# A change to a kernel

A Trainium2 kernel in Tile. Each change is traced through the code before it is run; then its result is given, and at the end why.

## The inputs

From the reference program:

~~~python
D_MODEL = 1024
BATCH = 1
SEQ = 512
DEPTH = 2
RW_HEADS = 8
RW_HEAD = 64
RW_DIM = RW_HEADS * RW_HEAD
RW_LORA_W = 64
RW_LORA_A = 64
RW_LORA_G = 128
RW_SPLITS = [RW_DIM, 2 * RW_DIM, 3 * RW_DIM, 3 * RW_DIM + RW_LORA_W,
             3 * RW_DIM + RW_LORA_W + RW_LORA_A]
SG_GROUPS = 4
SG_CHUNK = 128
SG_GROUP_DIM = 128
SG_DIM = SG_GROUPS * SG_GROUP_DIM
AB_SHIFT_DIM = 3 * RW_DIM + RW_LORA_W + RW_LORA_A + RW_LORA_G
AB_IN_DIM = AB_SHIFT_DIM + 2 * SG_DIM
AB_MIX_DIM = RW_DIM + SG_DIM
MLA_HEADS = 16
MLA_Q_RANK = 256
MLA_KV_RANK = 256
MLA_NOPE = 64
MLA_ROPE = 32
MLA_V = 64
MLA_QK = MLA_NOPE + MLA_ROPE
MLA_IN_DIM = MLA_Q_RANK + MLA_KV_RANK + MLA_ROPE
MLA_MIX_DIM = MLA_HEADS * MLA_V
ROPE_THETA = 10000.0
Q_BLOCK = 128
MEM_LEN = 256
XA_HEADS = 4
XA_HEAD = D_MODEL // XA_HEADS
MOE_GROUPS = 4
MOE_PER_GROUP = 8
MOE_EXPERTS = MOE_GROUPS * MOE_PER_GROUP
MOE_TOPK = 2
MOE_FF = 512
MOE_BLOCK = 128
DN_ALPHA = (2 * DEPTH) ** 0.25
LN_EPS = 1e-5
RMS_EPS = 1e-6
~~~

The reference program's inputs, by name, type and shape:

~~~text
x: float32 [1, 512, 1024]
mem: float32 [1, 256, 1024]
ab_w_in: float32 [1, 1024, 2816]
ab_mu: float32 [1, 1792]
rw_w0: float32 [1, 512]
rw_w2: float32 [1, 64, 512]
rw_a0: float32 [1, 512]
rw_a2: float32 [1, 64, 512]
rw_g2: float32 [1, 128, 512]
rw_k_k: float32 [1, 512]
rw_k_a: float32 [1, 512]
rw_r_k: float32 [1, 8, 64]
rw_gn_g: float32 [1, 512]
rw_gn_b: float32 [1, 512]
sg_ln_g: float32 [1, 4, 128]
sg_ln_b: float32 [1, 4, 128]
sg_ws: float32 [1, 4, 128, 128]
sg_b: float32 [1, 4, 128]
ab_w_out: float32 [1, 1024, 1024]
mla_w_in: float32 [1, 1024, 544]
mla_q_norm: float32 [1, 256]
mla_kv_norm: float32 [1, 256]
mla_wq_b: float32 [1, 256, 1536]
mla_wkv_b: float32 [1, 256, 2048]
mla_w_out: float32 [1, 1024, 1024]
ln1_g: float32 [2, 1024]
ln1_b: float32 [2, 1024]
xa_wq: float32 [2, 1024, 1024]
xa_wkv: float32 [2, 1024, 2048]
xa_wo: float32 [2, 1024, 1024]
ln2_g: float32 [2, 1024]
ln2_b: float32 [2, 1024]
moe_w_group: float32 [2, 1024, 4]
moe_b_group: float32 [2, 4]
moe_w_expert: float32 [2, 1024, 32]
moe_b_expert: float32 [2, 32]
moe_w_gate: float32 [2, 32, 1024, 512]
moe_w_up: float32 [2, 32, 1024, 512]
moe_w_down: float32 [2, 32, 512, 1024]
ln3_g: float32 [2, 1024]
ln3_b: float32 [2, 1024]
~~~

## The kernel

This version passes the check below. Parts that the changes do not touch are left out, as marked.

~~~python
import math
from contextlib import ExitStack, contextmanager
from itertools import islice
import numpy as np
import concourse.bass as bass
import concourse.tile as tile
from concourse import mybir
from concourse.bass import IndirectOffsetOnAxis
F32 = mybir.dt.float32
F32R = mybir.dt.float32r
BF16 = mybir.dt.bfloat16
I32 = mybir.dt.int32
# ... lines 13 to 18 left out
T = 512
NT = T // P
D = 1024
# ... lines 22 to 25 left out
SPAN = 1024
# ... lines 27 to 30 left out
class B:
    def __init__(self, nc, tc, A, out):
        self.nc, self.tc, self.A, self.out = nc, tc, A, out
        self.rings, self.nsplit = [], 4
# ... lines 35 to 50 left out
    def ring(self, st, name, n, at=0):
        p = self.pool(st, name, side="left")
        self.rings[at:at] = [(p, name, n)] * n
        st.callback(self.unring, name)
    def unring(self, name):
        self.rings = [r for r in self.rings if r[1] != name]
    def wtile(self, name="wc", dt=F32):
        p, tag, n = r = self.rings.pop(0)
        if n:
            self.rings.append(r)
        return p.tile([P, 2048], dt, name=name, tag=tag, bufs=n or 1)
    def same_tile(self, name):
        p, tag, n = self.rings[0]
        assert n == 1
        return p.tile([P, 2048], F32, name=name, tag=tag, bufs=1)
    def low(self):
        if isinstance(self.lo_eng, list):
            self.lo_eng.append(self.lo_eng.pop(0))
# ... lines 69 to 80 left out
    def gain(self, pool, n, l, tiles=(None, None)):
        return [self.bcast(pool, self.A[f"{n}_{x}"][l], D, f"ln{x}", t=t) for x, t in zip("gb", tiles)]
# ... lines 83 to 90 left out
    def rsqrt_steps(self, pool, v, n, eps, name, scale=1.0, op1=ALU.add):
# ... lines 92 to 104 left out
        for _ in range(3):
# ... lines 106 to 127 left out
    def layer_norm_steps(self, t, scale, g, b, share=256, src=None):
        V, S_, G_ = self.nc.vector, self.nc.scalar, self.nc.gpsimd
# ... lines 130 to 146 left out
def interleave(*gens):
    gens = [g if isinstance(g, tuple) else (g, 1) for g in gens]
    while gens:
        left = []
        for g, n in gens:
            try:
                for _ in range(n):
                    next(g)
                left.append((g, n))
            except StopIteration:
                pass
        gens = left
# ... lines 159 to 193 left out
def proj_cm(k, sp, w, c0, ncols, xh, xl, n, tag, consume, load=None):
    nc = k.nc
    cb = 0
    while cb * P < ncols:
# ... lines 198 to 212 left out
def proj_tm(k, sp, w, c0, xh, xl, ntok, tag, consume, by_token=False, order=(0, 1), fine=False):
    nc = k.nc
    pieces, ps = [], {}
    def mm(i, c, wh, wl):
        if i not in ps:
            ps[i] = k.psum(tag, name="ptm")
        for kk in range(2):
# ... lines 220 to 222 left out
            mm3(nc, ps[i], lh[:, j, s], ll[:, j, s], wh[:, kk, :], wl[:, kk, :], kc == order[0] * 4, kc == order[1] * 4 + 3)
    for half in order:
        raw = k.wchunk(w[half * 512:(half + 1) * 512, c0:c0 + 512].rearrange("(k p) n -> p k n", p=P),
                       (4, 512), name="wt")
        for q in range(2):
            wh, wl = wsplit(k, sp, raw[:, q * 2:q * 2 + 2, :], 2)
            if by_token:
                pieces.append((half * 2 + q, wh, wl))
# ... lines 231 to 242 left out
def run(gen):
    while True:
# ... lines 245 to 264 left out
def out_proj(k, pool, sp, w, yh, yl, gb, tags="ab", order=(0, 1), route=False, fine=False):
# ... lines 266 to 268 left out
    for half in range(2):
# ... lines 270 to 279 left out
        yield from proj_tm(k, sp, w, half * 512, yh, yl, NT, tags[half], consume, by_token=(half == 1), order=order, fine=fine)
def memory_keys(k, l, pool, place, mh, ml, tag):
# ... lines 282 to 284 left out
    def store(h):
        nc.scalar.dma_start(k.keys[l][:, h], t.pop(h).bitcast(F32))
# ... lines 287 to 297 left out
def memory_kv(k, l, place, sp, tag):
# ... lines 299 to 306 left out
    def store():
        while done:
            h, i, v = done.pop(0)
            for j in range(2):
                nc.sync.dma_start(k.vals[l][:, h:h + 2, j, i], v[j].bitcast(F32).rearrange("p (h d) -> p h d", h=2))
    for half in range(2):
        def consume(i, ps):
# ... lines 314 to 317 left out
            done.append((2 * half, i, v))
        yield from proj_tm(k, sp, A["xa_wkv"][l], D + half * 512, mh, ml, 2, tag, consume)
    store()
def early_keys(k, l, tag):
# ... lines 322 to 327 left out
    for b, _ in enumerate(memory_keys(k, l, None, lambda h: p.tile([P, D], F32R, name=f"kTe{h}", tag=f"last{h % 2}", bufs=1), mh, ml, tag)):
# ... lines 329 to 331 left out
def cross_attention(k, l, rs):
# ... lines 333 to 337 left out
    with ExitStack() as st:
# ... lines 339 to 354 left out
        with ExitStack() as s2:
# ... lines 356 to 371 left out
            def scores(h, i2):
# ... lines 373 to 379 left out
                V.tensor_reduce(mx, ps.rearrange("p (j m) -> p j m", j=2), axis=AX.X, op=ALU.min)
# ... lines 381 to 386 left out
            def values(h):
                pp = [k.psum("b", name=f"ppt{m}") for m in range(2)]
                for i2 in range(2):
                    e, sm = pe.pop((h, i2))
# ... lines 391 to 398 left out
                for m in range(2):
                    t = [pool.tile([P, T], F32R, name=f"pT{m}", tag=n, bufs=2) for n in ("ph", "pl")]
                    split(k, *t, pp[m], V)
                    pT.append(t)
# ... lines 403 to 433 left out
class Router:
    def __init__(self, k, rs, tmp, l, tag):
        self.k, self.tag, self.tmp = k, tag, tmp
        nc, A = k.nc, k.A
        self.p = p = k.pool(rs, f"hs{l}", side="left")
# ... lines 439 to 451 left out
        for n in range(EARLY):
            k.ring(rs, f"ring{l}{n}", 1, at=len(k.rings))
    def copy(self, i):
        return self.p.tile([P, KD, P], F32, name=f"hT{i}", tag=f"last{i % 2}", bufs=1)
# ... lines 456 to 485 left out
    def split(self, i):
        k = self.k
        if i == NT - 1:
            for j, t in enumerate((k.hhi, k.hlo)):
                t.append(self.p.tile([P, D], F32R, name=f"last{j}", tag=f"last{j}", bufs=1))
        k.nc.scalar.copy(k.hhi[i], k.h[:, i])
        k.nc.gpsimd.tensor_tensor(k.hlo[i], k.h[:, i], k.hhi[i].bitcast(F32), op=ALU.subtract)
    def logits(self, i):
        k, nc, V = self.k, self.k.nc, self.k.nc.vector
        pl = k.psum(self.tag, name="plog")
        hT = self.hT.pop(i)
# ... lines 497 to 521 left out
def cvec_layout(parts):
    cols, off = [], 0
    for name, v in parts:
# ... lines 525 to 527 left out
        cols.append(a)
# ... lines 529 to 532 left out
def mix_constants():
# ... lines 534 to 539 left out
    first = [np.tile((np.arange(T) % P != 0), (P, 1)), sel8.reshape(P, -1), p[:, None] <= p[None, :],
# ... lines 541 to 543 left out
    return [np.concatenate([np.asarray(a, np.float32) for a in x], 1) for x in (first, loop)]
MIXA, MIXB = mix_constants()
DECAY = math.exp(-0.5)
def mixer(k):
    nc, tc, A, c = k.nc, k.tc, k.A, k.cst
    V, S_, G_, E = nc.vector, nc.scalar, nc.gpsimd, nc.tensor
# ... lines 550 to 552 left out
    with ExitStack() as st:
# ... lines 554 to 556 left out
        KR = rw.tile([P, 4, 2, T], F32, name="KR")
# ... lines 558 to 568 left out
        with ExitStack() as s1:
# ... lines 570 to 588 left out
            def gates():
                for p in range(4):
                    for t, nm, r in ((vv[:, p], "w0", slice(0, 64)), (Bn[:, p], "a0", slice(64, 128))):
                        ps = k.psum("a", name="plora")
                        E.matmul(ps, wa2[r, p * P:(p + 1) * P], wa[r, :], start=True, stop=True)
                        last = S_.activation(t, ps, AF.Sigmoid, bias=col(nm, p))
                return last
# ... lines 596 to 630 left out
            last = gates()
# ... lines 632 to 634 left out
            for p in range(4):
                if p:
                    next(kgen)
                with tc.issue_after(last.ins):
# ... lines 639 to 641 left out
            def prep():
# ... lines 643 to 687 left out
                for i in range(1, 32):
                    V.tensor_tensor(prod[:, 0:i, 0:i], tr[:, 0:i, 0:i].rearrange("p j c -> p c j"),
                                    dd[:, None, 0:i, i].to_broadcast([P, i, i]), op=ALU.mult)
                    V.tensor_reduce(tr[:, i, 0:i], prod[:, 0:i, 0:i], axis=AX.X, op=ALU.add)
# ... lines 692 to 797 left out
            for n in (2, 2, 2, 2):
                next(fl)
                for _ in range(n):
                    next(pr)
            for _ in range(5):
                next(fl)
                for _ in range(4):
# ... lines 805 to 808 left out
        with ExitStack() as s2:
            k.keep_psums("mixl", a=4, b=4)
            k.ring(k.st, "ringB", 2)
            yp = k.pool(s2, "mxg", side="left")
# ... lines 813 to 823 left out
            def front(q):
                qs = chunk(q)
                F, VT = tl([8, 512], "F", 2), tl([512], "VT", 2)
                X0, X = tl([8, 128], "X0"), tl([8, 128], "X", 2)
                bv = tl([512], "bv", 2, tp)
                st_[q] = (F, VT, X, bv)
# ... lines 830 to 860 left out
                for n in range(2):
# ... lines 862 to 864 left out
                    (S_.copy, V.tensor_copy)[n](X[:, n * 4:n * 4 + 4], px.rearrange("p (u d) -> p u d", d=128))
                    yield
            def back(q):
                qs = chunk(q)
                F, VT, X, bv = st_[q]
                S0 = st_.get("S")
                Q, M = tl([4, 128], "Q", 2), tl([4, 64], "M", 2)
                for n in range(2):
                    pm = k.psum("b", name="pmq")
                    for w in range(2):
                        for j in range(2):
                            u = n * 4 + w * 2 + j
                            E.matmul(pm[64 * j:64 * j + 64, w * 192:w * 192 + 192], X[:, u, 64:128], F[:, u, 0:192], start=True, stop=True)
# ... lines 878 to 883 left out
                if q < NT - 1:
                    pn = k.psum("b", name="pn")
                    for p in range(4):
                        for j in range(2):
                            u, o = 2 * p + j, pn[64 * j:64 * j + 64, p * 64:p * 64 + 64]
                            E.matmul(o, F[:, u, 0:64], X[:, u, 0:64], start=(p == 0), stop=False, skip_group_check=True)
# ... lines 890 to 899 left out
                for p in range(4):
                    for j in range(2):
                        u, r = 2 * p + j, slice(64 * j, 64 * j + 64)
                        E.matmul(py[r, chunk(p)], X[:, u, 0:64], F[:, u, 64:192], start=(p == 0), stop=False, skip_group_check=True)
# ... lines 904 to 914 left out
            def tail(q):
                bv, yc = st_.pop(q)[3], st_.pop(("y", q))
# ... lines 917 to 945 left out
            op = out_proj(k, tp, sp, A["ab_w_out"], y, None, ln, tags="aa", order=(1, 0), fine=True)
            run(front(0))
            for q in range(NT - 1):
                gens = [back(q)]
                if q:
                    gens.append(tail(q - 1))
                gens.append((front(q + 1), 2))
# ... lines 953 to 959 left out
            def place(n, h=0):
                if n == "keys":
                    if not keys:
                        keys.append(rw.tile([P, 4096], F32R, name="mkeys", tag="KR", bufs=1))
# ... lines 964 to 988 left out
def mla(k):
# ... lines 990 to 992 left out
    with ExitStack() as st:
        k.keep_psums("mla", a=4, b=4)
        pool = k.pool(st, "mla")
        rt = pool.tile([P, ROPE.shape[1]], F32, name="rope")
        nc.gpsimd.dma_start(rt, A["rope"])
        qtab = [rt[:, 0:T], rt[:, T:2 * T]]
        cos = rt[:, 2 * T:2 * T + 128].rearrange("p (i c) -> p i c", i=NT)
        sin = rt[:, 2 * T + 128:2 * T + 256].rearrange("p (i c) -> p i c", i=NT)
        maskb = pool.tile([P, P], BF16, name="maskb")
        nc.gpsimd.tensor_copy(maskb, rt[:, 2 * T + 256:2 * T + 384])
# ... lines 1003 to 1011 left out
        def group_weights(hg):
# ... lines 1013 to 1015 left out
            for two, key in ((1, ("v", hg)), (0, hg)):
# ... lines 1017 to 1021 left out
                kvp[key] = hi, lo
        with ExitStack() as s1:
# ... lines 1024 to 1028 left out
            pp = [[k.psum("ab"[j], name="pin") for j in range(2)] for _ in range(NT)]
# ... lines 1030 to 1093 left out
        kE = [[None] * NB for _ in range(2)]
# ... lines 1095 to 1101 left out
        def group(hg):
            if ("v", hg) not in kvp:
                group_weights(hg)
            hi, lo = kvp.pop(("v", hg))
# ... lines 1106 to 1137 left out
        def scores(h, i):
# ... lines 1139 to 1144 left out
            V.tensor_reduce(mx, ps[:, :n], axis=AX.X, op=ALU.min)
# ... lines 1146 to 1154 left out
        def turn(h, i):
            n = (i + 1) * P
            pe, sm = pes.pop((h, i))
# ... lines 1158 to 1163 left out
        def values(h):
# ... lines 1165 to 1168 left out
            po, pT = pos[m], pTs.pop(h)
# ... lines 1170 to 1172 left out
            if j == 1:
                split(k, oh[:, m, :], ol[:, m, :], pos.pop(m))
        units = [(h, i) for h in range(NH) for i in range(NT)]
        prep(0)
        for n in range(len(units) + 5):
            if n < len(units):
                h, i = units[n]
                scores(h, i)
                if i == 1 and h + 1 < NH:
                    prep(h + 1)
            if 1 <= n < len(units) + 1:
                norm(*units[n - 1])
            if 3 <= n < len(units) + 3:
                turn(*units[n - 3])
            if 5 <= n and units[n - 5][1] == NT - 1:
                values(units[n - 5][0])
        s2.close()
        p3 = k.pool(st, "mla3")
        mm = pool.tile([P, 2, 2048], F32R, name="mm", tag="low")
        n = {"keys": 1024, "vh": 512, "vl": 512}
        mem = memory_kv(k, 1, lambda what, h=0: mm[:, int(what == "ml")] if what in ("mh", "ml")
                        else p3.tile([P, n[what]], F32R, name="m" + what, bufs=2), pool, "b")
        end_with(k, out_proj(k, pool, pool, A["mla_w_out"], oh, ol, k.gain(pool, "ln1", 1), tags="aa"), mem, 8, ExitStack())
def rope_tables():
    inv = (np.float32(10000.0) ** (-np.arange(16, dtype=np.float32) / np.float32(16))).astype(np.float32)
    ang = np.arange(T, dtype=np.float32)[:, None] * inv[None, :]
    cos, sin = np.cos(ang), np.sin(ang)
    c2 = np.concatenate([cos, cos], 1)
    s2 = np.concatenate([-sin, sin], 1)
    one = np.ones((T, 64), np.float32)
    even = np.concatenate([one, c2, s2], 1).T
    odd = np.concatenate([c2, s2, one], 1).T
    tm = [a.reshape(NT, P, 32).transpose(1, 0, 2).reshape(P, -1) for a in (c2, s2)]
    p = np.arange(P)
    mask = np.where(p[None, :] <= p[:, None], 0.0, BIG)
    scale = -(96 ** -0.5)
    return np.concatenate([even * scale, odd * scale] + tm + [mask], 1).astype(np.float32)
ROPE = rope_tables()
def mla_in_layout(w):
    return np.concatenate([w[:, :256], w[:, 512:528], w[:, 256:512], w[:, 528:]], -1)
def mla_wq_layout(w):
    w = w.reshape(256, 16, 96)
    nope, pe = w[:, :, :64], w[:, :, 64:]
    sw = np.concatenate([pe[:, :, 16:], pe[:, :, :16]], -1)
    out = np.empty((256, 16, 128), w.dtype)
    out[:, 0::2] = np.concatenate([nope, pe, sw], -1)[:, 0::2]
    out[:, 1::2] = np.concatenate([pe, sw, nope], -1)[:, 1::2]
    return out.reshape(256, 2048)
class WorkTiles:
    PLACES = {"wy": ("yh0", "yh1", "yl0", "yl1"), "wc": ("C",)}
    def __init__(self, k, pool):
        self.pool, self.views = pool, {}
        k.rings += [(pool, n, 0) for n in self.PLACES]
        self.early, self.late = self.scratch("xg", D), self.scratch("xT", D)
        self.get("G", F32R)
    def get(self, name, dt=F32, n=512):
        if name not in self.views:
            for place, names in self.PLACES.items():
                if name in names:
                    t = self.pool.tile([P, 2048], dt, name=place, tag=place, bufs=1)
                    self.views.update((x, t[:, j * 512:(j + 1) * 512]) for j, x in enumerate(names))
                    return self.views[name]
            self.views[name] = self.pool.tile([P, n], dt, name=name, tag=name, bufs=1)
        return self.views[name]
    def scratch(self, name, n):
        t, used = self.pool.tile([P, n], F32, name=name + "s", tag=name, bufs=1), [0]
        def make(shape, dt=F32):
            o, m = used[0], math.prod(shape)
            used[0] += m * mybir.dt.size(dt) // 4
            assert used[0] <= n
            v = t[:, o:used[0]]
            v = v if dt == F32 else v.bitcast(dt)
            if len(shape) == 1:
                return v
            d = "abc"[:len(shape)]
            return v.rearrange(f"p ({' '.join(d)}) -> p {' '.join(d)}", **dict(zip(d, shape)))
        return make
class ExpertWeights:
    def __init__(self, k, l):
        self.k, self.l = k, l
# ... lines 1253 to 1266 stand in the diff
            if e < NE - 2 or half == 0:
                self.ready[key] = k.wchunk(src, (2, D), name=name)
                return
            self.ready[key] = k.wtile(name).rearrange("p (a b) -> p a b", a=2)
            self.last.append((self.ready[key], src))
            if len(self.last) == 2:
                for kk in range(2):
                    for t, x in self.last:
                        k.nc.sync.dma_start(t[:, kk], x[:, kk])
        else:
            w = A["moe_w_gate"] if what == "g" else A["moe_w_up"]
            src = w[l, e, half * 512:(half + 1) * 512, :].rearrange("(k p) f -> p k f", p=P)
            self.ready[key] = k.wchunk(src, (4, FF), name=name)
    def take(self, *key):
# ... lines 1281 to 1288 stand in the diff
    h = k.h
    kept = ("tab", "key", "R", "o32", "val0", "val1")
    first = ("ge", "gr", "sel", "x0e", "x0r", "x1e", "x1r", "ohb", "tm")
    early, late, hot = work.early, work.late, work.scratch("hh", FF)
    def tl(shape, name, dt=F32):
        if name in kept or name in ("rhs0", "rhs1"):
            return (keep if name in kept else pool).tile([P] + list(shape), dt, name=name)
        return (early if name in first else late)(shape, dt)
    V = nc.vector
    L = k.router.L
    gl = L[:, :, 0:4]
    gm = tl([NT], "gm")
    V.tensor_reduce(gm, gl, axis=AX.X, op=ALU.max)
    gmb = gm[:, :, None].to_broadcast([P, NT, 4])
    def flat(t):
        return t.rearrange("p i n -> p (i n)")
    def firsts(x, mb, n, name):
        eq, run = tl([NT, n], name + "e"), tl([NT, n], name + "r")
        V.tensor_tensor(eq, x, mb, op=ALU.is_equal)
        V.tensor_tensor_scan(flat(run), c[f"two{n}"], flat(eq), 0.0, op0=ALU.mult, op1=ALU.add)
        return run
    lim = firsts(gl, gmb, 4, "g")
    V.tensor_scalar(lim, lim, 1.0, 2 * BIG, op0=ALU.is_equal, op1=ALU.mult)
    sel = tl([NT, 4, 8], "sel")
    V.scalar_tensor_tensor(sel, lim[:, :, :, None].to_broadcast([P, NT, 4, 8]), BIG,
                           L[:, :, 4:36].rearrange("p i (g e) -> p i g e", g=4), op0=ALU.subtract, op1=ALU.min)
    sel = sel.rearrange("p i g e -> p i (g e)")
    oo = tl([2, NT, NE], "o32")
    o32 = [oo[:, j] for j in range(2)]
    ohb = tl([NT, NE], "ohb", BF16)
    m = []
    for j in range(2):
        mj = tl([NT], f"m{j}")
        V.tensor_reduce(mj, sel, axis=AX.X, op=ALU.max)
        f = firsts(sel, mj[:, :, None].to_broadcast([P, NT, NE]), NE, f"x{j}")
        if j == 1:
            V.scalar_tensor_tensor(ohb, f, 1.0, o32[0], op0=ALU.is_equal, op1=ALU.add)
        V.tensor_scalar(o32[j], f, 1.0, None, op0=ALU.is_equal)
        if j == 0:
            V.scalar_tensor_tensor(sel, o32[0], -3 * BIG, sel, op0=ALU.mult, op1=ALU.add)
        m.append(mj)
    pr = k.psum("g", name="prank")
    nc.tensor.matmul(pr[:, :(NT + 1) * NE], c["oneb"], c["slotsb"], start=True, stop=False)
    nc.tensor.matmul(pr[:, :NT * NE], c["ltb"], flat(ohb), start=False, stop=False)
    for j in range(NT):
        nc.tensor.matmul(pr[:, (j + 1) * NE:(NT + 1) * NE], c["oneb"], ohb[:, j:j + 1].to_broadcast([P, NT - j, NE]),
                         start=False, stop=(j == NT - 1))
    p3 = pr[:, :(NT + 1) * NE].rearrange("p (i n) -> p i n", n=NE)
    key = tl([2, NT], "key")
    tm = tl([2, NT, NE], "tm")
    V.tensor_tensor(tm.rearrange("p j i n -> p j (i n)"), oo.rearrange("p j i n -> p j (i n)"),
                    pr[:, None, :NT * NE].to_broadcast([P, 2, NT * NE]), op=ALU.mult)
    V.tensor_reduce(key.rearrange("p j i -> p (j i)"), tm.rearrange("p j i n -> p (j i) n"), axis=AX.X, op=ALU.add)
    rt.update(key=key, o32=o32)
    yield
    R = tl([NT + 1, NE], "R")
    V.tensor_tensor(R[:, :NT], p3[:, :NT], c["slot"][:, None, :].to_broadcast([P, NT, NE]), op=ALU.subtract)
    V.tensor_copy(R[:, NT], p3[:, NT])
    rt.update(R=R)
    gs = tl([NT, 4], "gs")
    V.tensor_tensor(gs, gl, gmb, op=ALU.subtract)
    ge = tl([NT, 4], "gx")
    nc.scalar.activation(ge, gs, AF.Exp)
    pg = tl([NT], "pg")
    V.tensor_reduce(pg, ge, axis=AX.X, op=ALU.add)
    V.reciprocal(pg, pg)
    ex = tl([NT], "ex")
    V.tensor_tensor(ex, m[1], m[0], op=ALU.subtract)
    nc.scalar.activation(ex, ex, AF.Exp)
    vals = [tl([NT, 2], f"val{j}") for j in range(2)]
    for j in range(2):
        nc.scalar.copy(vals[j][:, :, 0], c["tokid"])
    gt = [v[:, :, 1] for v in vals]
    V.tensor_scalar(gt[0], ex, 1.0, None, op0=ALU.add)
    V.reciprocal(gt[0], gt[0])
    V.tensor_tensor(gt[0], gt[0], pg, op=ALU.mult)
    V.tensor_tensor(gt[1], gt[0], ex, op=ALU.mult)
    rowoh = hot([NT, P])
    ptb = k.psum("y", name="ptab")
    n = 0
    for j in range(2):
        poh = tl([NT, 16], f"poh{j}")
        V.tensor_reduce(poh, o32[j].rearrange("p i (a b) -> p i a b", b=2), axis=AX.X, op=ALU.add)
# ... lines 1372 to 1374 left out
        V.tensor_reduce(row, tp, axis=AX.X, op=ALU.add)
        V.scalar_tensor_tensor(row, row, -2.0 * SPAN, key[:, j], op0=ALU.mult, op1=ALU.add)
# ... lines 1377 to 1387 left out
    rt.update(tab=tab, vals=vals)
class ExpertRows:
    def __init__(self, k, pool, work, key, first, rows, tab, wts, col):
        self.k, self.pool, self.key, self.first_row, self.rows = k, pool, key, first, rows
        self.tab, self.wts, self.col = tab, wts, col
        self.work = work.get
        self.hidden = lambda: work.get("hh")
        self.ps = {}
    def select(self):
        k, pool, V = self.k, self.pool, self.k.nc.vector
        io, off = self.rows, self.key
        if self.first_row != 0.0:
            off = pool.tile([P, 2, NT], F32, name="koff", tag="koff", bufs=2)
            V.tensor_scalar(off, self.key, self.first_row, None, op0=ALU.subtract)
        self.G = G = self.work("G", F32R).rearrange("p (i n) -> p i n", n=P)
# ... lines 1403 to 1406 left out
    def scatter(self):
        k = self.k
        self.C = self.work("C", F32R)
# ... lines 1410 to 1412 left out
    def gather(self):
        k, nc = self.k, self.k.nc
        self.xg = self.pool.tile([P, D], F32, name="xg", tag="xg", bufs=1)
        for n in range(2):
            s = slice(n * 512, (n + 1) * 512)
            pg = k.psum("t", name="pg")
            for i in range(NT):
                for hv, last in ((k.hhi, False), (k.hlo, True)):
                    nc.tensor.matmul(pg, self.G[:, i, :], hv[i][:, s], start=(i == 0 and not last), stop=(i == NT - 1 and last))
            r = nc.scalar.copy(self.xg[:, s], pg)
        return r
    def turn(self):
        k, nc = self.k, self.k.nc
        self.xT = self.work("xT", n=D).rearrange("p (i n) -> p i n", n=P)
# ... lines 1427 to 1432 left out
    def first(self, what):
        k, nc, col = self.k, self.k.nc, self.col
        M = P // col
        self.ps[what] = ps = k.psum("g", name="p" + what)
        for half in range(2):
            w = [self.wts(j, what, half) for j in range(col)]
            for kk in range(4):
                for j in range(col):
                    nc.tensor.matmul(ps[j * M:(j + 1) * M, :], self.xT[:, half * 4 + kk, j * M:(j + 1) * M],
                                     w[j][:, kk, :], start=(half == 0 and kk == 0), stop=(half == 1 and kk == 3))
        if what == "g":
            self.hh = self.hidden()
            nc.scalar.activation(self.hh, ps, AF.Silu)
        else:
            nc.vector.tensor_mul(self.hh, self.hh, ps)
# ... lines 1448 to 1454 left out
    def second(self):
        k, nc, col = self.k, self.k.nc, self.col
        M = P // col
        py = [k.psum("y", name=f"py{n}") for n in range(2)]
# ... lines 1459 to 1467 left out
        for n in range(2):
            yh, yl = (self.work(f"{x}{n}", F32R) for x in ("yh", "yl"))
            nc.scalar.activation(yh, py[n], AF.Copy, scale=self.tab()[:, 1:2])
            nc.vector.scalar_tensor_tensor(yl, py[n], self.tab()[:, 1:2], yh.bitcast(F32), op0=ALU.mult, op1=ALU.subtract)
            self.y.append((yh, yl))
    def scattered(self, i, n, ps, start):
        yh, yl = self.y[n]
        for y, last in ((yh, False), (yl, True)):
            self.k.nc.tensor.matmul(ps, self.C[:, i * P:(i + 1) * P], y, start=start and not last, stop=last)
    def combine(self, first=0, tags="cccccccc"):
        k = self.k
        for m, tag in enumerate(tags):
            i, n = first + m // 2, m % 2
            s = slice(n * 512, (n + 1) * 512)
            pc = k.psum(tag, name="pc")
            self.scattered(i, n, pc, True)
            k.nc.vector.tensor_add(k.h[:, i, s], k.h[:, i, s], pc)
def overflow(k, pool, work, l, rt):
# ... lines 1486 to 1491 left out
    cnt = rt["R"][:, NT]
# ... lines 1493 to 1502 left out
    R = rt["R"][:, :NT]
# ... lines 1504 to 1507 left out
    V.tensor_scalar(b128, base, 128.0, None, op0=ALU.mult)
    V.tensor_tensor(t, t, b128[:, None, :].to_broadcast([P, NT, NE]), op=ALU.add)
    key = tl([2, NT], "key")
    tm = tl([NT, NE], "tm")
    for j in range(2):
        V.tensor_tensor(tm, rt["o32"][j], t, op=ALU.mult)
        V.tensor_reduce(key[:, j], tm, axis=AX.X, op=ALU.add)
    cur = tl([1], "cur")
    V.tensor_scalar(cur, base[:, 0:1], 0.0, None, op0=ALU.mult)
    n = nc.values_load(nt[0:1, 0:1], min_val=0, max_val=NB - 1)
    with tc.For_i(0, n, 1):
        c128 = tl([1], "c128")
        V.tensor_scalar(c128, cur, 128.0, None, op0=ALU.mult)
        koff = tl([2, NT], "koff")
        V.tensor_scalar(koff, key, c128, None, op0=ALU.subtract)
        le = tl([NE], "le")
        V.tensor_scalar(le, inc, cur, None, op0=ALU.is_le)
        ex = tl([1], "ex")
        V.tensor_reduce(ex, le, axis=AX.X, op=ALU.add)
        V.tensor_scalar(ex, ex, float(l * NE), None, op0=ALU.add)
        wi = tl([2, KD], "wi")
        V.scalar_tensor_tensor(wi[:, 0], ex.to_broadcast([P, KD]), float(D), c["krow"], op0=ALU.mult, op1=ALU.add)
        V.scalar_tensor_tensor(wi[:, 1], ex.to_broadcast([P, KD]), float(FF), c["krow"], op0=ALU.mult, op1=ALU.add)
        wx = tl([2, KD], "wx", I32)
        V.tensor_copy(wx, wi)
        po = k.psum("t", name="povt")
        m = 0
        for j in range(2):
            for i in range(NT):
                oh = pool.tile([P, P], F32, name="ooh", tag="ooh", bufs=2)
                V.tensor_scalar(oh, c["iota"], koff[:, j, i:i + 1], None, op0=ALU.is_equal)
                nc.tensor.matmul(po[:, :2], oh, rt["vals"][j][:, i, :], start=(m == 0), stop=(m == 7))
                m += 1
        tg = tl([2], "tg")
        V.tensor_copy(tg, po[:, :2])
        def wts(j, what, half):
            nk, nf = (2, D) if what == "d" else (4, FF)
            v = k.same_tile("wo").rearrange("p (a b) -> p a b", a=nk)
            src = A[{"g": "moe_w_gate", "u": "moe_w_up", "d": "moe_w_down"}[what]]
            for kk in range(nk):
                col = half * nk + kk
                nc.gpsimd.indirect_dma_start(
                    out=v[:, kk, :], out_offset=None, in_=src.rearrange("l e r f -> (l e r) f"),
                    in_offset=IndirectOffsetOnAxis(ap=wx[:, 1 if what == "d" else 0, col:col + 1], axis=0))
            return v
        x = ExpertRows(k, pool, work, key, c128, c["iota"], lambda: tg, wts, 1)
        x.hidden = lambda: x.xg[:, :FF]
        x.select(), x.scatter(), x.gather(), x.turn(), x.first("g"), x.first("u"), x.turn_hidden(), x.second(), x.combine()
        V.tensor_scalar(cur, cur, 1.0, None, op0=ALU.add)
def moe(k, rs, l, last, filler=None):
    nc, tc, A = k.nc, k.tc, k.A
    V = nc.vector
    h = k.h
    with ExitStack() as st:
        st.enter_context(k.psums(f"moe{l}", g=2, t=2, y=2, c=2))
        sp = st.enter_context(ExitStack())
        pool = k.pool(sp, f"moe{l}")
        rp = k.pool(sp, f"rt{l}")
        rt = {}
        n = len(k.rings)
        for j in range(EARLY, RD):
            k.ring(rs, f"ring{l}{j}", 1, at=n)
        work = WorkTiles(k, pool)
        st.enter_context(tc.manual_schedule(engines={mybir.EngineType.SP}))
        W = ExpertWeights(k, l)
        X = [ExpertRows(k, pool, work, None, 2.0 * SPAN * pr, k.cst["code"], lambda pr=pr: rt["tab"][:, pr],
                        lambda j, what, half, pr=pr: W.take(2 * pr + j, what, half), 2)
             for pr in range(NE // 2)]
        with ExitStack() as s1:
            route = routing(k, k.pool(s1, f"rtt{l}"), rp, work, rt, l)
            next(route)
            for x in X:
                x.key = rt["key"]
            with tc.issue_after(X[0].select().ins):
                gathered = X[0].gather()
                run(route)
            with tc.issue_after(gathered.ins):
                for i in range(NT):
                    k.router.accumulate(i)
            X[0].turn()
# ... lines 1588 to 1606 stand in the diff
                    x.second()
                    x.scatter()
        sums = {}
        def accumulator(i):
            sums[i] = [k.psum("cgty"[i], name=f"pacc{i}") for n in range(2)]
            for n in range(2):
                nc.tensor.matmul(sums[i][n], k.cst["ident"], h[:, i, n * 512:(n + 1) * 512], start=True, stop=False)
        accumulator(0)
        x.second()
        x.scatter()
        g = k.bcast(pool, A["ln3_g"][l], D, "g3", t=work.get("xT"))
        b = k.bcast(pool, A["ln3_b"][l], D, "b3", tag="xg")
        if filler:
            next(filler)
        for i in range(1, NT):
            accumulator(i)
        for i in range(NT):
            for n in range(2):
                x.scattered(i, n, sums[i][n], False)
        mv = [rp.tile([P, 2, 2], F32, name=f"mv3_{j}", tag=f"mv3_{j}") for j in range(2)]
        def stats(j):
            for i in range(2 * j, 2 * j + 2):
                st3 = k.ln_stats(rp, i)
                for n in range(2):
                    V.bn_stats(st3[:, n], sums[i][n])
                    yield
                V.bn_aggr(mv[j][:, i % 2], st3)
                yield
        def scales(j):
            r = yield from k.rsqrt_steps(rp, mv[j][:, :, 1], 2, 1e-5, f"ln3_{j}")
            nm = rp.tile([P, 2], F32, name=f"nm3_{j}", tag=f"nm3_{j}")
            V.scalar_tensor_tensor(nm, mv[j][:, :, 0], -1.0, r, op0=ALU.mult, op1=ALU.mult)
            yield
            scale[j] = [(mv[j][:, i, 0:1], r[:, i:i + 1], nm[:, i:i + 1]) for i in range(2)]
        def norms(j):
            for i in range(2 * j, 2 * j + 2):
                yield from k.layer_norm_steps(h[:, i, :], scale[j][i % 2], g, b, src=sums[i], share=448 if last else 256)
                if last:
                    nc.sync.dma_start(k.out[i * P:(i + 1) * P, :], h[:, i, :])
        scale = {}
        with tc.manual_schedule(engines={mybir.EngineType.SP, mybir.EngineType.DVE}) if last else ExitStack():
            run(stats(0))
            interleave((scales(0), 2), stats(1))
            interleave((scales(1), 2), norms(0))
            run(norms(1))
        if filler:
            run(filler)
CST = {}
def constants():
    parts = []
    off = 0
    def add(name, a):
        nonlocal off
        a = np.asarray(a, np.float32).reshape(P, -1)
        CST[name] = (off, a.shape[1])
        off += a.shape[1]
        parts.append(a)
    p = np.arange(P)
    add("ident", np.eye(P))
    add("lt", (p[:, None] < p[None, :]))
    add("one", np.ones((P, P)))
    add("iota", np.tile(p, (P, 1)))
    e = np.arange(NE)
    add("code", np.tile(p // CAP * SPAN + p % CAP, (P, 1)))
    add("slot", np.tile(e * SPAN, (P, 1)))
    add("slots", np.tile(np.concatenate([np.tile(e * SPAN / P, NT), 0 * e]), (P, 1)))
    add("two4", np.tile(2.0 * (np.arange(4) > 0), (P, NT)))
    add("two32", np.tile(2.0 * (e > 0), (P, NT)))
    add("tokid", p[:, None] + P * np.arange(NT)[None, :] + 1)
    add("krow", p[:, None] + P * np.arange(KD)[None, :])
    return np.concatenate(parts, 1)
CONST = constants()
def build(nc, tc, A, out, phases):
    k = B(nc, tc, A, out)
    with ExitStack() as st:
        k.dram = st.enter_context(tc.tile_pool(name="dram", bufs=1, space=DRAM))
        k.st = st
        k.const = k.pool(st, "const", side="left")
        ct = k.const.tile([P, CONST.shape[1]], F32, name="cst")
        k.cst = {n: ct[:, o:o + s] for n, (o, s) in CST.items()}
# ... lines 1687 to 1697 left out
        for ph in phases:
            if ph[0] != "mix" and len(k.rings) == 2:
# ... lines 1700 to 1702 left out
            elif ph[0] == "moe":
                with ExitStack() as rs:
                    k.ring(rs, "ringC", 4)
                    with k.psums("rt", a=4), ExitStack() as tmp:
# ... lines 1707 to 1764 left out
~~~

## The check

Each version is built for the chip and then run in the instruction-level simulator with its race detector on. The run must end, and the outputs must be finite and agree with the reference within bounds. A version can fail by a data race, a semaphore race, a deadlock, NaN or inf, wrong values, a read of memory that it has not written, or a refusal by the build. The simulator fills memory that was never written with NaN and refuses most reads of bytes that still belong to an earlier tile. Tile gives a tile its slot at its first write; tiles of one tag take their slots in the order in which the code first writes them, while other ready work may be reordered; a deadlock over slots is found when the kernel is built. The race detector takes semaphore waits and drains, with what follows from them, as order. Queue order serves between TensorE's matmuls and transposes, except in the row-tile case below; on another engine it does not order a compute instruction's write after an earlier compute instruction's read, whatever the distance. It also counts as data races, when nothing orders them, two engines on one PSUM bank and 32-partition quadrant, reads included; two matmuls from different row tiles of one tiling mode into one bank and quadrant; and two Pool instructions in which different Q7 cores both read or both write the same 16 partitions, the cores being counted from each operand's start partition. A wait on an engine's compute instruction covers its earlier compute instructions. Most reads of SBUF or PSUM bytes last written under another tensor's name are refused, padding included.

## Change 1, to the kernel above

~~~diff
--- before.py
+++ after.py
@@ -1253,14 +1253,13 @@
         todo = [(2 * pr + j, what, half) for pr in range(NE // 2) for what in "gud" for half in range(2) for j in range(2)]
         n = len(k.rings)
         self.todo = iter(todo[:7] + todo[8:10] + todo[12:n] + todo[7:8] + todo[10:12] + todo[n:])
-        self.left = len(todo)
-        self.ready, self.last = {}, []
+        self.ready, self.order, self.last = {}, [], []
         for _ in range(n):
             self.load()
     def load(self):
         k, A, l = self.k, self.k.A, self.l
         key = e, what, half = next(self.todo)
-        self.left -= 1
+        self.order.append(key)
         name = f"w{what}{l}_{e}_{half}"
         if what == "d":
             src = A["moe_w_down"][l, e, half * 256:(half + 1) * 256, :].rearrange("(k p) d -> p k d", p=P)
@@ -1281,8 +1280,10 @@
         if key not in self.ready:
             self.load()
         return self.ready.pop(key)
-    def load_all(self):
-        while self.left:
+    def load_until_spare(self):
+        rings, size = self.k.rings, len(self.k.rings)
+        used = [j for j in range(size) if self.order[j - size] not in self.ready]
+        for _ in range(max(j for j in used if rings[j][2] == 1)):
             self.load()
 def routing(k, pool, keep, work, rt, l):
     nc, A, c = k.nc, k.A, k.cst
@@ -1588,19 +1589,18 @@
         with tc.manual_schedule(engines={mybir.EngineType.PE}):
             for n, x in enumerate(X):
                 more = n + 1 < len(X)
-                if not more:
-                    W.load_all()
-                    while k.rings[0][2] != 1:
-                        k.rings.append(k.rings.pop(0))
-                    overflow(k, pool, work, l, rt)
                 x.first("g")
                 x.first("u")
                 if n:
                     X[n - 1].combine(0, "ccyy")
+                if n == len(X) - 2:
+                    X[n - 1].combine(2, "cccc")
+                    W.load_until_spare()
+                    overflow(k, pool, work, l, rt)
                 if more:
                     X[n + 1].select(), X[n + 1].gather()
                 x.turn_hidden()
-                if n:
+                if n and n != len(X) - 2:
                     X[n - 1].combine(2, "cccc")
                 if more:
                     X[n + 1].turn()
~~~

### Trace

1. Hunks in order.
 - `ExpertWeights.__init__`/`load`: the counter `left` goes, and a list `order` records each loaded key.
 - `load_all` becomes `load_until_spare`. It loads up to some ring slot of count 1, so that `k.rings[0]` is that slot.
 - In the `moe` loop, `overflow` moves from before `X[15].first` to iteration n = 14, after `X[14].first("g")` and `first("u")` and after both halves of `X[13].combine`. The rotation `while k.rings[0][2] != 1` goes.
 - The later `combine(2, "cccc")` is skipped at n = 14.
 - Touched: ring tags, the work tiles G, C, xT, yh/yl, hh and xg, PSUM tags g/t/y/c, and `h`.

2. Leftover names. `left` was read only by `load_all`, and `load_all` was called only in the removed block. The printed code has no other reader. `order` is set before the first `load()`.

3. Indexing of `order[j - size]`. `__init__` makes n = len(k.rings) loads, with n = R + 2. The two `WorkTiles` entries have count 0, so `wtile` pops them without returning them, and R entries remain in their original order. Each later load pops the front and appends. The last R loads therefore sit in `rings` order, and `rings[j]` last held `order[j - R]`. Early on the two one-shot loads would disturb this, so the count of loads at n = 14 is needed.

4. Loads at n = 14. `take` loads exactly one key, when it is missing. The initial permutation rearranges only early keys, since n is about a dozen or more against 192 keys. After `X[14].first("u")` the taken keys are 14*12 + 8 = 176, all loaded, and `ready` is empty. 176 is far beyond 2R, so the one-shot places are long past. `used` is every j, and `max` picks the last entry of count 1.

5. Could `next(self.todo)` run out? 192 - 176 = 16 keys remain, and at most R - 1 are loaded. Exhaustion needs R of 18 or more. Each slot is 2048*4 = 8 KiB, so 18 slots take 144 KiB; the two work places add 16, `h` 16, and `hhi`/`hlo` 32. That is already 208 KiB, the usable SBUF per partition that the Trainium skill gives on its SBUF page, with constants, xg, xT, G and hh still to come. So R is below 18.

6. Trial with R = 13, with count-2 and count-4 entries at indices 0..5 (RD is left out, so this is only an example). The position is (176 - 15) mod 13 = 5. The rotated list is 5, 6..12, 0..4, and the last count-1 entry is index 12, at j = 7. Seven loads go out: the four d keys of pair 14 and three g keys of pair 15. Then `rings[0]` is index 12, whose weight was taken and whose matmuls are already written. With R = 15 the position is 9, j = 14, and 14 loads fit within 16. The `assert n == 1` in `same_tile` holds in both.

7. Do the prefetch loads deadlock on slots? SP and PE keep program order. Each of the j loads overwrites a slot whose last content was read by matmuls written before the loads, because `ready` was empty. None waits on PE work that comes after the `For_i`.

8. Loads after the loop. The next on-demand load takes `rings[0]`, the slot of the overflow's `"wo"` tiles. Those tiles were read inside the loop, so the release comes before. Later load t reuses the slot of load t - R, whose key precedes all outstanding keys. At an on-demand load every earlier key has been taken, so nothing unread is displaced.

9. The last pair of d weights. `self.last.append(...)` delays the DMA until `len(self.last) == 2`. The removed `load_all` always loaded both first. Now the keys (30,"d",1) and (31,"d",1) may be loaded inside `X[15].second()`. If that took j = 0 and issued its matmul before taking j = 1, it would read an unwritten tile. `first` builds `w = [self.wts(j, what, half) for j in range(col)]` before any matmul. The loop body of `second` is left out, so this stays a residual risk. The todo order (half outer, j inner) does agree with taking both j together.

10. Work tiles that overflow overwrites. `WorkTiles.get` returns the same view each time, so live data counts.
 - C and yh/yl: `X[13].combine(0, "ccyy")` and `combine(2, "cccc")` precede overflow, so X[13]'s last reads are written first. `X[14].scatter()` and `second()` come later.
 - G: X[14] gathered at n = 13, and `X[15].select()` follows overflow.
 - xT: X[14]'s reads are in `first("g")` and `first("u")`, both before. `X[15].turn()` comes after.
 - xg: each `gather` makes a new tile of the bufs=1 tag. X[14]'s was consumed by `turn`.

11. hh is the one live tile. X[14] has written it with Silu and `tensor_mul`, and `X[14].turn_hidden()` reads it after overflow. Inside overflow, `x.hidden = lambda: x.xg[:, :FF]` replaces `work.get("hh")`, so `first` writes xg there. xg was already turned in that trip. The body of `turn_hidden` is left out; X[14]'s own transposed hidden does not exist yet. Overflow's `tl` is left out as well.

12. The old place compared. There, overflow ran with X[14]'s C and yh/yl waiting and X[15].xT ready. Those three would be clobbered whenever the loop made a trip; at the new place none of them is live. The move therefore narrows what overflow can damage.

13. Does every combine happen exactly once? X[13]: both halves at n = 14, and the later line is skipped by `n != len(X) - 2`. X[14]: both halves at n = 15. X[12]: at n = 13, unchanged. X[15] goes through `scattered` into the final sums. Overflow's own `combine` adds into `h` before `accumulator(0)` reads it. Gathers read `hhi`/`hlo`, not the updated `h`.

14. PSUM. `X[14].ps["g"]` and `["u"]` are consumed by the ScalarE and VectorE instructions before overflow, and the c and y tiles by `tensor_add`. Two slots per tag therefore come free without later PE work. Tile's tracking orders the cross-engine accesses by bank.

15. koff. `X[15].select` now allocates it after the loop, rotating bufs=2.

16. Weighing. No certain fault appears on the printed lines. The riskiest new access is X[14].hh kept across the overflow loop; `x.hidden = lambda: x.xg[:, :FF]` closes it. The delayed last DMA is the other open place, and would show as a read of unwritten memory. The forecast is a pass.

Verdict before the run: it passes the check (chance of passing: 79 in 100).

### Result

The version passed the check. It also gave the right result on a Trainium2 chip.

## Why change 1 passed

A near version deadlocked:

~~~text
DeadlockException: Deadlock detected!
Tile wd0_31_1_6951 (needed by I-6953, InstDMACopy from kernel.py::1275) is waiting for a slot of tag 'ringC0' of pool 'ringC0' (bufs=4); all of that tag's slots are held by wd0_28_0_6922, wd0_30_1_6950, wd0_31_0_6948, wg0_30_1_6934.
If the tiles on a line above must be live at the same time, raise bufs= for their tag or give some of them another tag.
  line 1762, in kernel: with tile.TileContext(nc) as tc:
~~~

From that version to this one:

~~~diff
--- before.py
+++ after.py
@@ -1254,6 +1254,5 @@
         n = len(k.rings)
         self.todo = iter(todo[:7] + todo[8:10] + todo[12:n] + todo[7:8] + todo[10:12] + todo[n:])
-        self.left = len(todo)
-        self.ready, self.last = {}, []
+        self.ready, self.order, self.last = {}, [], []
         for _ in range(n):
             self.load()
@@ -1261,5 +1260,5 @@
         k, A, l = self.k, self.k.A, self.l
         key = e, what, half = next(self.todo)
-        self.left -= 1
+        self.order.append(key)
         name = f"w{what}{l}_{e}_{half}"
         if what == "d":
@@ -1282,6 +1281,8 @@
             self.load()
         return self.ready.pop(key)
-    def load_all(self):
-        while self.left:
+    def load_until_spare(self):
+        rings, size = self.k.rings, len(self.k.rings)
+        used = [j for j in range(size) if self.order[j - size] not in self.ready]
+        for _ in range(max(j for j in used if rings[j][2] == 1)):
             self.load()
 def routing(k, pool, keep, work, rt, l):
@@ -1595,7 +1596,5 @@
                 if n == len(X) - 2:
                     X[n - 1].combine(2, "cccc")
-                    W.load_all()
-                    while k.rings[0][2] != 1:
-                        k.rings.append(k.rings.pop(0))
+                    W.load_until_spare()
                     overflow(k, pool, work, l, rt)
                 if more:
~~~

The easiest place to break was the prefetch before the moved `overflow`. At n = 14, after `x.first("g")` and `x.first("u")`, 14·12 + 8 = 176 of 192 keys are taken and `ready` is empty, leaving 16.

The near version's `load_all` writes all 16 loads before the loop. The first key is `wd0_28_0`, the sixteenth `wd0_31_1`. The message has `wd0_31_1` waiting for `ringC0`, all four slots held, `wd0_28_0` among them. That tile is read by X[14]'s `second()`, which the code writes after `overflow`. The load comes before the loop, its slot's release after it: a cycle. The four holders are the 1st, 7th, 14th and 15th loads; with the sixteenth stuck behind the first, the ring likely has 15 entries.

`load_until_spare` loops `max(j for j in used if rings[j][2] == 1)` times, so at most `size - 1`. No entry is used twice, and every slot reused has its readers written earlier. It also leaves a count-1 entry in front for `assert n == 1`.

In the kernel before the change, `load_all` stood at n = 15, after X[14]'s `second()`. Only 12 keys remained, all of pair 15.

The rule comes from the code and the message. The version passed on the chip too.

The trace in hindsight. Step 7 decided it, with steps 3 and 4: the prefetch goes at most once round a ring whose readers are already written.

In step 6's "With R = 15 the position is 9, j = 14", the position holds for any layout, but j = 14 follows only from its invented one. The message likely puts `ringC0` at j = 0, 6, 13 and 14 of 15, so j is at most 12; the conclusion stands.

Steps 9 and 11 left the bodies of `second` and `turn_hidden` open; the pass settles the delayed last pair for this run. Step 12's "Those three would be clobbered whenever the loop made a trip" agrees with the printed code, where `second` writes the shared `yh`/`yl` views; parts of `overflow`, `scatter` and `turn` are left out, and this run does not test it. Whether the test makes any trip is not shown, so the pass does not settle the survival of X[14]'s `hh` across a trip.

To carry over. When prefetched loads are moved ahead of a loop while SP and PE keep program order, count them against the ring's slots: a load written before the loop must not need a slot whose current tile is read only after it.
